# A change to a kernel

A Trainium2 kernel in raw Bass. Each change is traced through the code before it is run; then its result is given, and at the end why.

## The inputs

From the reference program:

~~~python
D_MODEL = 1024
BATCH = 1
SEQ = 512
DEPTH = 2
DEC_BATCH = 1
DEC_SEQ = 64
PAST_LEN = 256
CHUNK = 64
N_A = DEPTH // 2
N_B = DEPTH - N_A
A_HEADS = 16
Q_LORA = 384
KV_LORA = 256
NOPE_DIM = 64
ROPE_DIM = 32
V_DIM = 64
QK_DIM = NOPE_DIM + ROPE_DIM
ROPE_THETA = 10000.0
Q_BLOCK = 128
B_HEADS = 16
B_HEAD_DIM = D_MODEL // B_HEADS
LEFT_CHUNKS = 8
B_WINDOW = LEFT_CHUNKS * CHUNK
REL_CLIP = 128
P_HEADS = 8
N_KEYS = 128
N_EXPERTS = N_KEYS * N_KEYS
P_DKEY = 128
P_HALF = P_DKEY // 2
P_TOPK = 16
PEER_BLOCK = 128
NEG = -1e30
kernel_name = "yoco_mla_band_peer_stream_step"
_drawn_inputs = setup_inputs
def setup_inputs(seed: int = 0) -> dict:
    key = jax.random.key(seed)
    ks = iter(jax.random.split(key, 48))
    def nrm(shape, scale):
        return jax.random.normal(next(ks), shape, jnp.float32) * scale
    def gain(shape):
        return 1.0 + nrm(shape, 0.05)
    D = D_MODEL
    b_cache = min(B_WINDOW, PAST_LEN)
    return {
        "x_prompt": nrm((BATCH, SEQ, D), 1.0),
        "x_sample": nrm((DEC_BATCH, DEC_SEQ, D), 1.0),
        "c_prompt": nrm((BATCH, D), 1.0),
        "c_sample": nrm((DEC_BATCH, D), 1.0),
        "cache_a_ckv": nrm((N_A, DEC_BATCH, PAST_LEN, KV_LORA), 1.0),
        "cache_a_krope": nrm((N_A, DEC_BATCH, PAST_LEN, ROPE_DIM), 1.0),
        "cache_b_k": nrm((DEC_BATCH, b_cache, B_HEADS, B_HEAD_DIM), 1.0),
        "cache_b_v": nrm((DEC_BATCH, b_cache, B_HEADS, B_HEAD_DIM), 1.0),
        "ada_w": nrm((DEPTH, D, 6 * D), 0.5 * D ** -0.5),
        "ada_b": nrm((DEPTH, 6 * D), 0.02),
        "norm_mix_w": gain((DEPTH, D)),
        "norm_ffn_w": gain((DEPTH, D)),
        "a_w_in": nrm((N_A, D, Q_LORA + KV_LORA + ROPE_DIM), D ** -0.5),
        "a_q_lora_norm": gain((N_A, Q_LORA)),
        "a_kv_lora_norm": gain((N_A, KV_LORA)),
        "a_w_uq": nrm((N_A, Q_LORA, A_HEADS * QK_DIM), Q_LORA ** -0.5),
        "a_w_ukv": nrm((N_A, KV_LORA, A_HEADS * (NOPE_DIM + V_DIM)), KV_LORA ** -0.5),
        "a_q_norm": gain((N_A, QK_DIM)),
        "a_k_norm": gain((N_A, QK_DIM)),
        "a_w_o": nrm((N_A, A_HEADS * V_DIM, D), (A_HEADS * V_DIM) ** -0.5),
        "kv_ada_w": nrm((D, 2 * D), 0.5 * D ** -0.5),
        "kv_ada_b": nrm((2 * D,), 0.02),
        "kv_norm_w": gain((D,)),
        "b_w_kv": nrm((D, 2 * B_HEADS * B_HEAD_DIM), D ** -0.5),
        "b_k_norm": gain((B_HEAD_DIM,)),
        "b_w_q": nrm((N_B, D, B_HEADS * B_HEAD_DIM), D ** -0.5),
        "b_q_norm": gain((N_B, B_HEAD_DIM)),
        "b_rel_bias": nrm((N_B, B_HEADS, 2 * REL_CLIP + 1), 0.5),
        "b_w_o": nrm((N_B, B_HEADS * B_HEAD_DIM, D), (B_HEADS * B_HEAD_DIM) ** -0.5),
        "p_w_q": nrm((DEPTH, D, P_HEADS * P_DKEY), D ** -0.5),
        "p_subkeys": nrm((DEPTH, P_HEADS, 2, N_KEYS, P_HALF), P_HALF ** -0.5),
        "p_u": nrm((DEPTH, N_EXPERTS, D), D ** -0.5),
        "p_v": nrm((DEPTH, N_EXPERTS, D), P_HEADS ** -0.5),
    }
def setup_inputs(seed=0):
    import zlib
    import numpy as np
    out = dict(_drawn_inputs(seed))
    spreads = {}
    factors = {'cache_a_krope': 3.75,
     'norm_ffn_w': 2.802,
     'a_q_lora_norm': 8.0,
     'a_q_norm': 8.0,
     'a_k_norm': 8.0,
     'b_q_norm': 8.0,
     'b_rel_bias': 2.943}
    for name, (base, spread) in spreads.items():
        noise = np.random.default_rng([zlib.crc32(name.encode()), seed]).standard_normal(out[name].shape)
        drawn = base * np.exp(spread * noise) if base else spread * noise
        out[name] = __import__('jax').numpy.asarray(drawn.astype(out[name].dtype))
    for name, factor in factors.items():
        out[name] = (out[name] * factor).astype(out[name].dtype)
    return out
~~~

## The kernel

This version passes the check below. Parts that the changes do not touch are left out, as marked.

~~~python
from contextlib import ExitStack
import numpy as np
import concourse.bass as bass
from concourse import mybir
F32 = mybir.dt.float32
U32 = mybir.dt.uint32
ALU = mybir.AluOpType
ACT = mybir.ActivationFunctionType
AX = mybir.AxisListType
D = 1024
C = D // 128
SEQ = 512
DEC = 64
PAST = 256
CHUNK = 64
HEADS = 16
Q_LORA = 384
KV_LORA = 256
NOPE = 64
ROPE = 32
HALF = ROPE // 2
QK = NOPE + ROPE
# ... lines 23 to 26 left out
PH = 8
NKEYS = 128
TOPK = 16
# ... lines 30 to 33 left out
TILES = 5
PT = SEQ // 128
ROWS = [128] * PT + [DEC]
# ... lines 37 to 40 left out
V_SLOTS = 8
STRIDE = 32
WINDOW = 64
EXPERTS = PH * TOPK
COLS = [EXPERTS] * PT + [EXPERTS // 2]
FIRST = 4
STRIP = 512
ORDER = [PT] + list(range(PT))
# ... lines 49 to 51 left out
def build(nc, a, o):
    ctx = ExitStack()
    with ctx:
# ... lines 55 to 57 left out
        def sem(name):
            if name not in sem_names:
                sem_names[name] = ctx.enter_context(nc.semaphore(name))
            return sem_names[name]
        X = sb("X", TILES * D)
        G = sb("G", 2 * D)
        A = sb("A", 43936)
# ... lines 65 to 88 left out
        ringA = [A[:, 22560 + 1792 * b:24352 + 1792 * b] for b in range(2)]
        ringB = [A[:, 22560 + 1152 * b:23712 + 1152 * b] for b in range(2)]
        strips = [A[:, 24864 + STRIP * b:24864 + STRIP * (b + 1)] for b in range(2)]
# ... lines 92 to 103 left out
        cand, rest = temps[:, 0:256], temps[:, D:D + 256]
# ... lines 105 to 113 left out
        soft = A[:, 42272:42400]
# ... lines 115 to 163 left out
        qA_dram = scratch("qA_scratch", TILES, HEADS, QK, 128)
        kA_dram = [scratch("kAp_scratch", HEADS, QK, SEQ), scratch("kAs_scratch", HEADS, QK, PAST + DEC)]
        vA_dram = [scratch("vAp_scratch", C, 128, PT, 128), scratch("vAs_scratch", C, 128, 3, 128)]
        qB_dram = scratch("qB_scratch", TILES, C, 128, 128)
        kB_dram = [scratch("kBp_scratch", C, 128, SEQ), scratch("kBs_scratch", C, 128, DEC)]
        vB_dram = [scratch("vBp_scratch", C, 128, PT, 128), scratch("vBs_scratch", C, DEC, 128)]
        def unit(layer, k):
            return layer * TILES + k
        def u_at(u):
# ... lines 173 to 188 stand in the diff
            n = keys_of(t)
# ... lines 190 to 197 left out
        def pull(side, n=1):
            for _ in range(n):
                next(side, None)
        block = ctx.enter_context(nc.Block())
        @block.sync
        def _(sp):
            def load(dst, src, name, **kw):
                sp.dma_start(dst, src, **kw).then_inc(sem(name), 16)
# ... lines 206 to 209 left out
            with sp.Fori(0, ADA_BLOCKS // 4) as r:
                for b in range(4):
                    sp.wait_ge(sem("ada_freed"), r * 4 + b + 1)
                    sp.dma_start(ada_w[b], a["ada_w"][bass.ds(r * 4 + b, 1), :, :].rearrange("a p (c n) -> (a p) c n", c=C)).then_inc(sem(f"ada_w{b}_loaded"), 16)
# ... lines 214 to 222 left out
            sp.wait_ge(sem("ada_freed"), ADA_BLOCKS + 2)
            load(w_in, a["w_in"].rearrange("(p c) n -> p c n", c=C), "w_in_loaded")
            sp.wait_ge(sem("ada_freed"), ADA_BLOCKS + 4)
# ... lines 226 to 228 left out
            sp.wait_ge(sem("mods_summed"), ADA_BLOCKS + 4)
            load(mod_dram.rearrange("s j n -> s (j n)"), ada_bias, "mods_stored")
            sp.wait_ge(sem("mods_stored"), 16)
# ... lines 232 to 235 left out
            def store_keys_A(kind, k):
# ... lines 237 to 239 left out
                sp.wait_ge(sem("v_copied"), n + 1)
                load(vA_dram[s][:, 0:r, b, :].rearrange("g p n -> p g n"), Vst[0:r, :].rearrange("p (g n) -> p g n", g=C), "vA_stored")
                sp.wait_ge(sem("keysT_copied"), n + 1)
                load(kA_dram[s][:, :, 128 * b:128 * b + r].rearrange("h p n -> p h n"), KTst[0:QK, :, 0:r], "kA_stored")
            for k in range(2):
                if k == 1:
                    sp.wait_ge(sem("keys_normed"), 1)
                    sp.wait_ge(sem("keys_multiplied"), 1)
# ... lines 248 to 250 left out
            for i, t in enumerate(ORDER):
                r = ROWS[t]
                sp.wait_ge(sem("latents_normed"), i + 1)
                ckv, kr = (o["ckv_p"][rows_of(t), :], o["kr_p"][rows_of(t), :]) if t < PT else (o["ckv_s"], o["kr_s"])
# ... lines 255 to 257 left out
                sp.wait_ge(sem("qT_copied"), i + 1)
                load(qA_dram[t, :, :, 0:r].rearrange("h p n -> p h n"), qT[0:QK, :, 0:r], "qA_stored")
# ... lines 260 to 301 stand in the diff
                if layer == 0:
                    sp.wait_ge(sem("vA_stored"), 16 * len(KEYS_A))
                    sp.wait_ge(sem("kA_stored"), 16 * len(KEYS_A))
# ... lines 305 to 320 stand in the diff
                    break
                sp.wait_ge(sem("mixed"), TILES)
                gate_row(G_mix, "mix1", 1, "mix_gate_loaded")
                load(rows_r[:, 0:2 * BD], a["bqk"].partition_broadcast(128), "bqk_loaded")
                sp.wait_ge(sem("pq_multiplied"), 2 * TILES)
                load(w_k, a["w_kv"][:, 0:D].rearrange("(p c) n -> p c n", c=C), "w_k_loaded")
                sp.wait_ge(sem("experts_added"), TILES)
# ... lines 328 to 332 left out
                for i, t in enumerate(ORDER):
                    r = ROWS[t]
                    dk, dv = (o["bk_p"][rows_of(t), :], o["bv_p"][rows_of(t), :]) if t < PT else (o["bk_s"][PAST - DEC:, :], o["bv_s"][PAST - DEC:, :])
                    sp.wait_ge(sem("bk_normed"), i + 1)
                    load(dk, kn_b[0:r, :], "bk_stored")
                    sp.wait_ge(sem("bv_copied"), i + 1)
# ... lines 339 to 341 left out
                    sp.wait_ge(sem("bkT_copied"), i + 1)
                    load(kB_dram[0][:, :, rows_of(t)].rearrange("g p n -> p g n") if t < PT else kB_dram[1].rearrange("g p n -> p g n"),
                         kTst[:, :, 0:r], "kB_stored")
                    sp.wait_ge(sem("bqT_copied"), i + 1)
                    load(qB_dram[t, :, :, 0:r].rearrange("g p n -> p g n"), qTst[:, :, 0:r], "qB_stored")
                sp.wait_ge(sem("bq_turned"), TILES)
                for name in ("bk_stored", "bv_stored", "vB_stored", "kB_stored", "qB_stored"):
                    sp.wait_ge(sem(name), 16 * TILES)
            for k, t in enumerate(ORDER):
                sp.wait_ge(sem("experts_added"), unit(1, k) + 1)
                load(o["y_p"][rows_of(t), :] if t < PT else o["y_s"], xt[t][0:ROWS[t], :], "y_stored")
            sp.wait_ge(sem("y_stored"), 16 * TILES)
            sp.wait_ge(sem("kept_past_stored"), 32)
        @block.tensor
        def _(pe):
# ... lines 357 to 370 left out
            with pe.Fori(0, ADA_BLOCKS // 4) as g:
                for b in range(4):
                    pe.wait_ge(sem("mods_summed"), g * 4 + b + 1)
                    pe.wait_ge(sem(f"ada_w{b}_loaded"), (g + 1) * 16)
# ... lines 375 to 402 left out
            for i, t in enumerate(ORDER):
# ... lines 404 to 426 left out
                for h in range(HEADS):
                    ins = pe.transpose(P[0:QK, h // 4, (h % 4) * 128:(h % 4) * 128 + r], qn[0:r, h, :], ident[0:r, 0:r])
# ... lines 429 to 431 left out
            def attention(layer, k):
                t, u = ORDER[k], unit(layer, k)
# ... lines 434 to 444 stand in the diff
                            ring = ringA[pair % 2][0:QK, :]
                            lhs = ring[:, 1536 + 128 * (i % 2):1536 + 128 * (i % 2) + r]
                            rhs = ring[:, 512 * (i % 2):512 * (i % 2) + nk]
                        else:
                            ring = ringB[pair % 2][64 * (i % 2):64 * (i % 2) + 64, :]
                            lhs, rhs = ring[:, 1024:1024 + r], ring[:, 0:nk]
                        masked = layer == 0 and t < PT
                        ins = pe.matmul(P[0:r, n % 2, 0:nk], lhs, rhs, start=True, stop=not masked, skip_group_check=True)
                        if masked:
# ... lines 454 to 461 stand in the diff
                        for b, size in enumerate(bl):
# ... lines 463 to 471 stand in the diff
                        V = (ringA[pair % 2][:, 1024:1536] if layer == 0 else ringB[pair % 2][:, 512:1024]).rearrange("p (b n) -> p b n", n=128)
                        p0 = 64 * (h % 2)
                        for b, size in enumerate(bl):
# ... lines 475 to 483 stand in the diff
            def out_chunk(layer, k, c):
                t, u = ORDER[k], unit(layer, k)
                r, pair = ROWS[t], C * u + c
# ... lines 487 to 493 stand in the diff
                ins.then_inc(sem("out_chunks"), 1)
            def select(layer, k):
                t, u = ORDER[k], unit(layer, k)
                turn_norm(f"ffn{layer}", t)
                pe.wait_ge(sem("hT_ready"), norm_at[f"ffn{layer}", t] + 1)
                for c in range(C):
                    ins = pe.transpose(P[:, 2 + c // 4, (c % 4) * 128:(c % 4) * 128 + 128], hT[:, c, :], ident[:, :])
# ... lines 501 to 506 stand in the diff
                    ins.then_inc(sem("pq_multiplied"), 1)
                    yield
                pe.wait_ge(sem("pq_copied"), u + 1)
                pe.wait_ge(sem("h_row_ready"), u + 1)
                for c in range(C):
                    ins = pe.transpose(P[:, c // 4, (c % 4) * 128:(c % 4) * 128 + 128], qsb[:, c * 128:(c + 1) * 128], ident[:, :])
                ins.then_inc(sem("pq_turned"), 1)
                yield
                pe.wait_ge(sem("pqT_copied"), u + 1)
                pe.wait_ge(sem("skT_loaded"), 16 * (layer + 1))
                for g in range(2 * PH):
                    h, half = g // 2, g % 2
                    ins = pe.matmul(P[:, 2 + 2 * (h // 4) + half, (h % 4) * 128:(h % 4) * 128 + 128],
                                    qTp[64 * half:64 * half + 64, h, :], skT[64 * half:64 * half + 64, h, :], start=True, stop=True,
                                    skip_group_check=True)
                ins.then_inc(sem("key_scores_ready"), 1)
                yield
# ... lines 524 to 529 stand in the diff
                    for i in range(2):
# ... lines 531 to 533 left out
            def turn_weights(layer, k):
                t, u = ORDER[k], unit(layer, k)
                pe.wait_ge(sem("weights_ready"), u + 1)
                if t < PT:
                    ins = pe.transpose(P[:, 3, 0:128], weight[:, 0:128], ident[:, :])
                else:
                    for i in range(2):
# ... lines 541 to 583 stand in the diff
                r = ROWS[t]
# ... lines 585 to 610 left out
                ins.then_inc(sem("bq_turned"), 1)
# ... lines 612 to 619 stand in the diff
            step = Chain(act, "act_steps")
            row_sum = stat[:, 32:48]
            def squares(kind, t):
                r, k = ROWS[t], ORDER.index(t)
# ... lines 624 to 627 left out
                done, count = {"mix0": ("mixed", 0), "ffn0": ("mixed", k + 1), "mid": ("experts_added", k + 1), "ffn1": ("mixed", TILES + k + 1)}[kind]
# ... lines 629 to 633 left out
            act.activation(cT[:, 2 * C:4 * C], cT[:, 0:2 * C], ACT.Exp, scale=-1.0).then_inc(sem("c_exp"), 1)
            act.wait_ge(sem("eps_ready"), 1)
            def keys_A(kind, k):
# ... lines 637 to 648 left out
                act.activation(stat[0:r, 48:64], stat[0:r, 32:48], ACT.Sqrt, scale=1.0 / QK, bias=eps[0:r, :]).then_inc(sem("keys_rms"), 1)
# ... lines 650 to 653 left out
            for i, t in enumerate(ORDER):
# ... lines 655 to 673 left out
                act.activation(stat[0:r, 80:96], stat[0:r, 64:80], ACT.Sqrt, scale=1.0 / QK, bias=eps[0:r, :]).then_inc(sem("q_rms"), 1)
                act.wait_ge(sem("q_turned"), i + 1)
                for b in range(4):
                    ins = act.copy(qT[0:QK, 4 * b:4 * b + 4, 0:r], P[0:QK, b, :].rearrange("p (c n) -> p c n", c=4)[:, :, 0:r])
                ins.then_inc(sem("qT_copied"), 1)
# ... lines 679 to 685 stand in the diff
                        if n >= 2:
                            act.wait_ge(sem("probs_turned"), n - 1)
# ... lines 688 to 695 stand in the diff
                        full = sum(size == 128 for size in bl)
                        src = P[:, 2, :].rearrange("p (b n) -> p b n", n=128)
                        ins = act.copy(probT[m % 2][:, 0:full, 0:r], src[:, 0:full, 0:r])
# ... lines 699 to 706 stand in the diff
                            act.wait_ge(sem("out_chunks"), C * u)
                        act.copy(oT[:, c, 0:r], P[:, 3, 0:r]).then_inc(sem("heads_copied"), 1)
                    yield
            def select(layer, k):
                t, u = ORDER[k], unit(layer, k)
                squares(f"ffn{layer}", t)
                act.wait_ge(sem("h_turned_back"), u + 1)
                for b in range(2):
# ... lines 715 to 721 stand in the diff
                    act.wait_ge(sem("pq_multiplied"), 2 * u + b + 1)
                    ins = act.copy(qsb[:, 512 * b:512 * b + 512], P[:, 4 + b, :])
                ins.then_inc(sem("pq_copied"), 1)
                act.wait_ge(sem("pq_turned"), u + 1)
                act.wait_ge(sem("out_chunks"), C * (u + 1))
                for b in range(2):
                    ins = act.copy(qTp[:, 4 * b:4 * b + 4, :], P[:, b, :].rearrange("p (c n) -> p c n", c=4))
                ins.then_inc(sem("pqT_copied"), 1)
                act.wait_ge(sem("key_scores_ready"), u + 1)
# ... lines 731 to 742 stand in the diff
                act.wait_ge(sem("dots_done"), u_at(u) + n)
# ... lines 744 to 761 stand in the diff
                r = ROWS[t]
# ... lines 763 to 786 left out
                for b in range(2):
# ... lines 788 to 795 stand in the diff
            step = Chain(dve, "dve_steps")
# ... lines 797 to 799 left out
            def divide(kind, t):
                r, i = ROWS[t], norm_at[kind, t]
# ... lines 802 to 879 left out
            for i, t in enumerate(ORDER):
# ... lines 881 to 894 left out
                dve.tensor_reduce(stat[0:r, 64:80], qT_r[0:r, 0:HEADS * QK].rearrange("p (h e) -> p h e", h=HEADS), AX.X, ALU.add).then_inc(sem("q_squares_summed"), 1)
# ... lines 896 to 903 left out
                rotate(qn, r, t if t < PT else 2).then_inc(sem("q_normed"), 1)
                dve.wait_ge(sem("q_normed"), i + 1)
                copy_keys_A("new", t)
            def attention(layer, k):
                t, u = ORDER[k], unit(layer, k)
                r, nk = ROWS[t], keys_of(t)
                for i in range(HEADS + 1):
                    n = u * HEADS + i
                    if i:
                        m = n - 1
                        dve.wait_ge(sem("probs_ready"), m + 1)
                        if m >= 2:
                            dve.wait_ge(sem("probs_turned"), m - 1)
                        step(dve.reciprocal(stat[0:r, 18:19], row_sum[0:r, i - 1:i]))
                        dve.tensor_scalar(turner[m % 2][0:r, 0:r], ident[0:r, 0:r], stat[0:r, 18:19], None, ALU.mult)\
                           .then_inc(sem("turner_ready"), 1)
                    if i < HEADS:
                        dve.wait_ge(sem("scores_ready"), n + 1)
                        peak = stat[0:r, 16 + n % 2:17 + n % 2]
                        if layer == 0:
                            if n >= 2:
                                dve.wait_ge(sem("probs_ready"), n - 1)
                            dve.tensor_reduce(peak, P[0:r, n % 2, 0:nk], AX.X, ALU.max, negate=True).then_inc(sem("max_ready"), 1)
                        else:
                            m = n - TILES * HEADS
                            off = STRIP - nk if t < PT else 128
                            dve.wait_ge(sem("probs_turned"), n - 1)
                            dve.wait_ge(sem(f"strip{m % 2}_loaded"), 16 * (m // 2 + 1))
                            dve.tensor_tensor_reduce(probs[n % 2][0:r, 0:nk], P[0:r, n % 2, 0:nk], strips[m % 2][0:r, off:off + nk], -1.0, -LOWEST,
                                                     ALU.add, ALU.min, peak).then_inc(sem("max_ready"), 1)
                    yield
                dve.wait_ge(sem("out_chunks"), C * (u + 1))
                dve.wait_ge(sem("mix_gate_loaded"), 16 * (MIX_GATES[u] + 1))
                step(dve.tensor_tensor(xn[0:r, :].rearrange("p (b n) -> p b n", b=2), P[0:r, 4:6, :],
                                       G_mix[0:r, :].rearrange("p (b n) -> p b n", b=2), ALU.mult))
                dve.tensor_tensor(xt[t][0:r, :], xt[t][0:r, :], xn[0:r, :], ALU.add).then_inc(sem("mixed"), 1)
                dve.wait_ge(sem("mixed"), u + 1)
                yield
# ... lines 942 to 957 left out
            def decode(layer, k, group):
# ... lines 959 to 961 left out
                sf = soft[:, at].rearrange("p (h k) -> p h k", h=n)
                dve.tensor_tensor(sf, best[:, lo:hi, :], bc(best[:, lo:hi, 0:1], [128, n, TOPK]), ALU.subtract).then_inc(sem("best_shifted"), 1)
# ... lines 964 to 990 left out
                mine = slice(lo * TOPK // every, hi * TOPK // every)
                dve.tensor_scalar(expert[u % 2][:, mine], chosen[:, mine], 2.0, None, ALU.mult).then_inc(sem("experts_chosen"), 1)
                dve.wait_ge(sem("best_exp"), 2 * u + group + 1)
                step(dve.tensor_reduce(stat[:, 24:24 + n], sf, AX.X, ALU.add))
                step(dve.reciprocal(stat[:, 24:24 + n], stat[:, 24:24 + n]))
                for p, e, off, every in parts:
                    ins = dve.tensor_tensor(gate[u % 2][p:e, lo * TOPK // every:hi * TOPK // every].rearrange("p (h k) -> p h k", h=n),
                                            soft[p:e, at].rearrange("p (h k) -> p h k", h=n)[:, :, off:TOPK:every],
# ... lines 999 to 1006 stand in the diff
                turned(kind, t)
                ins = modulate(kind, t, hT)
                if t == PT:
                    step(ins)
# ... lines 1011 to 1017 stand in the diff
                    yield from decode(layer, k, group)
            def dot(layer, k, j):
                u = unit(layer, k)
# ... lines 1021 to 1025 left out
            def list_rows(layer, k):
# ... lines 1027 to 1034 left out
                ins.then_inc(sem("expertsT_ready"), 1)
            def weigh(layer, k):
                t, u = ORDER[k], unit(layer, k)
# ... lines 1038 to 1040 left out
            def spread_weights(layer, k):
                t, u = ORDER[k], unit(layer, k)
                dve.wait_ge(sem("weights_turned"), u + 1)
# ... lines 1044 to 1050 stand in the diff
                        spread_piece(layer, k, piece)
                else:
                    for i in range(2):
                        at = slice(64 * i, 64 * i + 64)
                        ins = dve.tensor_copy(spread_at[at, :, 31].rearrange("p (m j) -> p m j", j=2), P[at, 2 + i, 0:64].rearrange("p (j m) -> p m j", m=STRIDE))
                    ins.then_inc(sem("weights_spread"), 4)
# ... lines 1057 to 1081 stand in the diff
                            list_rows(layer, k)
                        elif j == 1 and k:
                            weigh(layer, k - 1)
                        elif j == 3:
# ... lines 1086 to 1088 left out
                                add_experts(layer, k - 2)
                        elif k >= 2 and j == 46:
# ... lines 1091 to 1099 stand in the diff
                add_experts(layer, TILES - 2)
# ... lines 1101 to 1108 stand in the diff
                sums, rms = stat[0:r, columns:columns + 16], stat[0:r, columns + 16:columns + 32]
# ... lines 1110 to 1146 left out
                ins.then_inc(sem("bkT_copied"), 1)
# ... lines 1148 to 1155 stand in the diff
            def gather_u(layer, k, j):
                u = unit(layer, k)
# ... lines 1158 to 1163 left out
            def gather_v(layer, k, i):
                t, u = ORDER[k], unit(layer, k)
                js = ROWS[t] // STRIDE
# ... lines 1167 to 1173 stand in the diff
            for layer in range(2):
                pool.wait_ge(sem("q_turned" if layer == 0 else "bq_turned"), TILES)
                pool.memset(spread, 0.0).then_inc(sem("spread_zeroed"), 1)
                for k in range(TILES + 1):
                    us = COLS[ORDER[k]] if k < TILES else 0
                    vs = ROWS[ORDER[k - 1]] if k else 0
                    for j in range(max(us, vs)):
                        for i in range(us * j // max(us, vs), us * (j + 1) // max(us, vs)):
                            if i in (0, us // 2):
                                pool.wait_ge(sem("experts_chosen"), 2 * unit(layer, k) + (1 if i == 0 else 2))
                            gather_u(layer, k, i)
                        for i in range(vs * j // max(us, vs), vs * (j + 1) // max(us, vs)):
                            if i == 0:
                                pool.wait_ge(sem("expertsT_ready"), unit(layer, k - 1) + 1)
# ... lines 1188 to 1192 left out
def kernel(x_prompt, x_sample, c_prompt, c_sample, cache_a_ckv, cache_a_krope, cache_b_k, cache_b_v,
# ... lines 1194 to 1212 left out
    strips = np.stack([ext[:, 127 - q:127 - q + STRIP] for q in range(128)], axis=1)
# ... lines 1214 to 1243 left out
~~~

## The check

Each version is built for the chip and then run in the instruction-level simulator with its race detector on. The run must end, and the outputs must be finite and agree with the reference within bounds. A version can fail by a data race, a semaphore race, a deadlock, NaN or inf, wrong values, a read of memory that it has not written, or a refusal by the build. The simulator fills memory that was never written with NaN and refuses most reads of bytes that still belong to an earlier tile.

## Change 1, to the kernel above

~~~diff
--- before.py
+++ after.py
@@ -173,16 +173,12 @@
             return sum(COLS[ORDER[i % TILES]] for i in range(u))
         def v_at(u):
             return sum(ROWS[ORDER[i % TILES]] for i in range(u))
-        def groups_before(at):
-            u = 0
-            while v_at(u + 1) <= at:
-                u += 1
-            return STRIDE * u + (at - v_at(u)) // (ROWS[ORDER[u % TILES]] // STRIDE)
-        def loads_of(pair):
-            layer, t = pair // C // TILES, ORDER[pair // C % TILES]
-            return (3 if t < PT else 4) if layer == 0 else (3 if t < PT else 5)
-        def loaded(pair):
-            return 16 * sum(loads_of(p) for p in range(pair % 2, pair + 1, 2))
+        def groups_at(u):
+            return v_at(u) // 2
+        def keys_loaded(pair):
+            return 16 * sum(3 if p // C == 5 and ORDER[0] == PT else 2 for p in range(pair % 2, pair + 1, 2))
+        def values_loaded(pair):
+            return 16 * sum(1 if ORDER[p // C % TILES] < PT else 2 for p in range(pair % 2, pair + 1, 2))
         def keys_of(t):
             return 128 * (t + 1) if t < PT else PAST + DEC
         def blocks_of(t):
@@ -260,42 +256,65 @@
             def attention(layer, k):
                 t, u = ORDER[k], unit(layer, k)
                 r, nk, s = ROWS[t], keys_of(t), seq_of(t)
-                for g in range(C):
+                def keys(g):
                     pair = C * u + g
                     if pair >= 2:
-                        sp.wait_ge(sem("values_summed"), 2 * (pair - 1))
-                    name = f"pair{pair % 2}_loaded"
+                        sp.wait_ge(sem("scores_ready"), 2 * (pair - 1))
+                    name = f"keys{pair % 2}_loaded"
                     if layer == 0:
                         ring = ringA[pair % 2]
                         load(ring[0:QK, 0:1024].rearrange("p (h n) -> p h n", h=2)[:, :, 0:nk],
                              kA_dram[s][2 * g:2 * g + 2, :, 0:nk].rearrange("h p n -> p h n"), name)
-                        V = ring[:, 1024:1536].rearrange("p (b n) -> p b n", n=128)
+                        load(ring[0:QK, 1536:1792].rearrange("p (h n) -> p h n", h=2)[:, :, 0:r],
+                             qA_dram[t, 2 * g:2 * g + 2, :, 0:r].rearrange("h p n -> p h n"), name)
+                        return
+                    ring = ringB[pair % 2]
+                    load(ring[:, 1024:1024 + r], qB_dram[t, g, :, 0:r], name)
+                    if t < PT:
+                        load(ring[:, 0:nk], kB_dram[0][g, :, 0:nk], name)
+                    else:
+                        load(ring[:, 0:PAST], a["past_kT"][128 * g:128 * g + 128, :], name)
+                        load(ring[:, PAST:PAST + DEC], kB_dram[1][g, :, :], name)
+                def values(g):
+                    pair = C * u + g
+                    if pair >= 2:
+                        sp.wait_ge(sem("values_summed"), 2 * (pair - 1))
+                    name = f"values{pair % 2}_loaded"
+                    V = (ringA[pair % 2][:, 1024:1536] if layer == 0 else ringB[pair % 2][:, 512:1024]).rearrange("p (b n) -> p b n", n=128)
+                    if layer == 0:
                         full = nk // 128
                         load(V[:, 0:full, :], vA_dram[s][g, :, 0:full, :], name)
                         if nk % 128:
                             load(V[0:DEC, full, :], vA_dram[s][g, 0:DEC, full, :], name)
-                        load(ring[0:QK, 1536:1792].rearrange("p (h n) -> p h n", h=2)[:, :, 0:r],
-                             qA_dram[t, 2 * g:2 * g + 2, :, 0:r].rearrange("h p n -> p h n"), name)
+                    elif t < PT:
+                        load(V[:, 0:t + 1, :], vB_dram[0][g, :, 0:t + 1, :], name)
                     else:
-                        ring = ringB[pair % 2]
-                        V = ring[:, 512:1024].rearrange("p (b n) -> p b n", n=128)
-                        if t < PT:
-                            load(ring[:, 0:nk], kB_dram[0][g, :, 0:nk], name)
-                            load(V[:, 0:t + 1, :], vB_dram[0][g, :, 0:t + 1, :], name)
-                        else:
-                            load(ring[:, 0:PAST], a["past_kT"][128 * g:128 * g + 128, :], name)
-                            load(ring[:, PAST:PAST + DEC], kB_dram[1][g, :, :], name)
-                            load(V[:, 0:2, :], a["past_v"].rearrange("(b p) n -> p b n", p=128)[:, :, 128 * g:128 * g + 128], name)
-                            load(V[0:DEC, 2, :], vB_dram[1][g, :, :], name)
-                        load(ring[:, 1024:1024 + r], qB_dram[t, g, :, 0:r], name)
-                        for h in (2 * g, 2 * g + 1):
-                            m = k * HEADS + h
-                            if m >= 2:
-                                sp.wait_ge(sem("max_ready"), TILES * HEADS + m - 1)
-                            load(strips[m % 2], a["bias_strips"][h], f"strip{m % 2}_loaded")
+                        load(V[:, 0:2, :], a["past_v"].rearrange("(b p) n -> p b n", p=128)[:, :, 128 * g:128 * g + 128], name)
+                        load(V[0:DEC, 2, :], vB_dram[1][g, :, :], name)
+                def biases(g):
+                    for h in (2 * g, 2 * g + 1):
+                        m = k * HEADS + h
+                        if m >= 2:
+                            sp.wait_ge(sem("max_ready"), TILES * HEADS + m - 1)
+                        load(strips[m % 2], a["bias_strips"][h], f"strip{m % 2}_loaded")
+                def out_rows(g):
+                    pair = C * u + g
                     if pair >= 2:
                         sp.wait_ge(sem("out_chunks"), pair - 1)
                     load(w_o[pair % 2], a["w_oA" if layer == 0 else "w_oB"][128 * g:128 * g + 128, :], f"w_o{pair % 2}_loaded")
+                keys(0)
+                if layer == 1:
+                    biases(0)
+                keys(1)
+                values(0)
+                for g in range(C):
+                    if g + 2 < C:
+                        keys(g + 2)
+                    if g + 1 < C:
+                        if layer == 1:
+                            biases(g + 1)
+                        values(g + 1)
+                    out_rows(g)
             def gate_row(dst, kind, s, name):
                 load(dst, mod_dram[s, GATE[kind], :].partition_broadcast(128), name)
             for layer in range(2):
@@ -305,16 +324,16 @@
                     sp.wait_ge(sem("qA_stored"), 16 * TILES)
                     sp.wait_ge(sem("lat_stored"), 32 * TILES)
                     sp.wait_ge(sem("q_turned"), TILES)
-                attention(layer, 0)
                 load(w_pq, a["p_w_q"][layer].rearrange("(p c) n -> p c n", c=C), "w_pq_loaded")
                 load(skT, a["skT"][layer], "skT_loaded")
+                attention(layer, 0)
                 if layer == 0:
                     gate_row(G_ffn, "ffn0", 1, "ffn_gate_loaded")
                 sp.wait_ge(sem("mixed"), unit(layer, 0) + 1)
                 gate_row(G_mix, f"mix{layer}", 0, "mix_gate_loaded")
                 for k in range(1, TILES):
                     attention(layer, k)
-                    if k == 3:
+                    if k == 4:
                         sp.wait_ge(sem("experts_added"), unit(layer, 0) + 1)
                         gate_row(G_ffn, f"ffn{layer}", 0, "ffn_gate_loaded")
                 if layer == 1:
@@ -434,11 +453,11 @@
                 r, nk, bl = ROWS[t], keys_of(t), blocks_of(t)
                 if u:
                     pe.wait_ge(sem("scores_copied"), u)
-                for i in range(HEADS + 2):
+                for i in range(HEADS + 3):
                     n = u * HEADS + i
                     if i < HEADS:
                         pair = n // 2
-                        pe.wait_ge(sem(f"pair{pair % 2}_loaded"), loaded(pair))
+                        pe.wait_ge(sem(f"keys{pair % 2}_loaded"), keys_loaded(pair))
                         if n >= 2:
                             pe.wait_ge(sem("probs_ready"), n - 1)
                         if layer == 0:
@@ -454,8 +473,8 @@
                             ins = pe.matmul(P[0:r, n % 2, nk - CHUNK:nk], masks[:, 0:128], masks[:, 128:128 + CHUNK],
                                             start=False, stop=True, skip_group_check=True)
                         ins.then_inc(sem("scores_ready"), 1)
-                    if 1 <= i <= HEADS:
-                        m = n - 1
+                    if 2 <= i < HEADS + 2:
+                        m = n - 2
                         pe.wait_ge(sem("turner_ready"), m + 1)
                         if m:
                             pe.wait_ge(sem("probs_copied"), m)
@@ -463,9 +482,11 @@
                             ins = pe.matmul(P[0:size, 2, b * 128:b * 128 + r], probs[m % 2][0:r, b * 128:b * 128 + size],
                                             turner[m % 2][0:r, 0:r], start=True, stop=True, skip_group_check=True)
                         ins.then_inc(sem("probs_turned"), 1)
-                    if i >= 2:
-                        m, h = n - 2, i - 2
+                    if i >= 3:
+                        m, h = n - 3, i - 3
                         pair = m // 2
+                        if h % 2 == 0:
+                            pe.wait_ge(sem(f"values{pair % 2}_loaded"), values_loaded(pair))
                         pe.wait_ge(sem("probs_copied"), m + 1)
                         if pair and h % 2 == 0:
                             pe.wait_ge(sem("heads_copied"), pair)
@@ -475,9 +496,8 @@
                             ins = pe.matmul(P[p0:p0 + 64, 3, 0:r], V[0:size, b, p0:p0 + 64], probT[m % 2][0:size, b, 0:r],
                                             start=(b == 0), stop=(b == len(bl) - 1), skip_group_check=True)
                         ins.then_inc(sem("values_summed"), 1)
-                    if i >= 4 and i % 2 == 0:
-                        c = (i - 4) // 2
-                        out_chunk(layer, k, c)
+                    if i >= 5 and i % 2 == 1:
+                        out_chunk(layer, k, (i - 5) // 2)
                     yield
                 out_chunk(layer, k, C - 1)
                 yield
@@ -487,7 +507,7 @@
                 pe.wait_ge(sem("heads_copied"), pair + 1)
                 pe.wait_ge(sem(f"w_o{pair % 2}_loaded"), 16 * (pair // 2 + 1))
                 if u and c == 0:
-                    pe.wait_ge(sem("expertsT_ready"), u)
+                    pe.wait_ge(sem("expertsT_ready"), u - 1 if k else u)
                 for b in range(2):
                     ins = pe.matmul(P[0:r, 4 + b, :], oT[:, c, 0:r], w_o[pair % 2][:, 512 * b:512 * b + 512],
                                     start=(c == 0), stop=(c == C - 1), skip_group_check=True)
@@ -501,6 +521,8 @@
                 ins.then_inc(sem("h_turned_back"), 1)
                 yield
                 pe.wait_ge(sem("w_pq_loaded"), 16 * (layer + 1))
+                if u:
+                    pe.wait_ge(sem("expertsT_ready"), u)
                 for b in range(2):
                     for c in range(C):
                         ins = pe.matmul(P[:, 4 + b, :], hT[:, c, :], w_pq[:, c, 512 * b:512 * b + 512], start=(c == 0), stop=(c == C - 1))
@@ -524,6 +546,7 @@
             def turn_experts(layer, k):
                 t, u = ORDER[k], unit(layer, k)
                 pe.wait_ge(sem("experts_chosen"), 2 * u + 2)
+                pe.wait_ge(sem("mixed"), min(u + 2, TILES * (layer + 1)))
                 if t < PT:
                     ins = pe.transpose(P[:, 4, 0:128], chosen[:, 0:128], ident[:, :])
                 else:
@@ -541,43 +564,53 @@
                         at = slice(64 * i, 64 * i + 64)
                         ins = pe.matmul(P[at, 2 + i, 0:64], weight[at, 0:64], ident[at, at], start=True, stop=True, skip_group_check=True)
                 ins.then_inc(sem("weights_turned"), 1)
-            def add_values(layer, k, m):
+            def add_values(layer, k, g):
                 t, u = ORDER[k], unit(layer, k)
                 js = ROWS[t] // STRIDE
-                if m % 8 == 0:
-                    pe.wait_ge(sem("weights_spread"), 4 * u + m // 8 + 1)
-                for j in range(js):
+                m, j0 = 2 * g // js, 2 * g % js
+                if g % 16 == 0:
+                    pe.wait_ge(sem("weights_spread"), 4 * u + g // 16 + 1)
+                for j in (j0, j0 + 1):
                     at = v_at(u) + m * js + j
                     pe.wait_ge(sem(f"v{at % V_SLOTS}_gathered"), 16 * (at // V_SLOTS + 1))
                 for b in range(2):
-                    for j in range(js):
+                    for j in (j0, j0 + 1):
                         at = v_at(u) + m * js + j
                         w = STRIDE * ((m * js + j) % WINDOW) + STRIDE - 1 - m
                         ins = pe.matmul(Y[32 * j:32 * j + 32, b, :], spread[:, w:w + STRIDE], v_slot[at % V_SLOTS][:, 512 * b:512 * b + 512],
                                         start=(m == 0), stop=(m == STRIDE - 1), skip_group_check=True)
                 ins.then_inc(sem("values_added"), 1)
             def side(layer, k):
-                if k < TILES:
-                    yield from attention(layer, k)
-                    yield from select(layer, k)
+                if k + 1 < TILES:
+                    yield from select(layer, k + 1)
+                if k + 2 < TILES:
+                    yield from attention(layer, k + 2)
             def experts(layer):
+                for _ in attention(layer, 0):
+                    pass
+                for _ in select(layer, 0):
+                    pass
+                for _ in attention(layer, 1):
+                    pass
                 turn_experts(layer, 0)
                 for k in range(TILES + 1):
-                    rest = side(layer, k + 1)
+                    rest = side(layer, k)
                     if k:
-                        u = unit(layer, k - 1)
+                        u, groups = unit(layer, k - 1), ROWS[ORDER[k - 1]] // 2
                         turn_weights(layer, k - 1)
                         if u:
                             pe.wait_ge(sem("experts_added"), u)
-                        for m in range(STRIDE):
-                            add_values(layer, k - 1, m)
-                            pull(rest, 2)
+                        for g in range(groups):
+                            add_values(layer, k - 1, g)
+                            e = EXPERTS * (g + 1) // groups
+                            if e <= 16:
+                                pull(rest, EXPERTS // groups // 2)
+                            elif e >= 24 and e % 4 == 0:
+                                pull(rest)
                     for _ in rest:
                         pass
                     if k + 1 < TILES:
                         turn_experts(layer, k + 1)
-            for _ in side(0, 0):
-                pass
             experts(0)
             turn_norm("mid", ORDER[0])
             for i, t in enumerate(ORDER):
@@ -612,8 +645,6 @@
             pe.wait_ge(sem("bkT_copied"), TILES)
             pe.wait_ge(sem("bqT_copied"), TILES)
             pe.wait_ge(sem("bv_copied"), TILES)
-            for _ in side(1, 0):
-                pass
             experts(1)
         @block.scalar
         def _(act):
@@ -679,7 +710,7 @@
             def attention(layer, k):
                 t, u = ORDER[k], unit(layer, k)
                 r, nk, bl = ROWS[t], keys_of(t), blocks_of(t)
-                for i in range(HEADS + 2):
+                for i in range(HEADS + 4):
                     n = u * HEADS + i
                     if i < HEADS:
                         act.wait_ge(sem("max_ready"), n + 1)
@@ -688,8 +719,8 @@
                         src, sign = (P[0:r, n % 2, 0:nk], 1.0) if layer == 0 else (probs[n % 2][0:r, 0:nk], -1.0)
                         act.activation(probs[n % 2][0:r, 0:nk], src, ACT.Exp, scale=sign, bias=stat[0:r, 16 + n % 2:17 + n % 2],
                                        accum_out=row_sum[0:r, i:i + 1]).then_inc(sem("probs_ready"), 1)
-                    if 1 <= i <= HEADS:
-                        m = n - 1
+                    if 2 <= i < HEADS + 2:
+                        m = n - 2
                         act.wait_ge(sem("probs_turned"), m + 1)
                         if m >= 2:
                             act.wait_ge(sem("values_summed"), m - 1)
@@ -699,8 +730,8 @@
                         if full < len(bl):
                             ins = act.copy(probT[m % 2][0:bl[-1], full, 0:r], src[0:bl[-1], full, 0:r])
                         ins.then_inc(sem("probs_copied"), 1)
-                    if i >= 3 and i % 2 == 1:
-                        c = (i - 3) // 2
+                    if i >= 5 and i % 2 == 1:
+                        c = (i - 5) // 2
                         act.wait_ge(sem("values_summed"), u * HEADS + 2 * c + 2)
                         if c == 0 and u:
                             act.wait_ge(sem("key_scores_ready"), u)
@@ -715,7 +746,6 @@
                     ins = act.copy(hrow[u % 2].rearrange("n (p c) -> n c p", c=C)[:, 4 * b:4 * b + 4, :],
                                    P[:, 2 + b, :].rearrange("n (c p) -> n c p", c=4))
                 ins.then_inc(sem("h_row_ready"), 1)
-                yield
                 if u:
                     act.wait_ge(sem("experts_chosen"), 2 * u)
                 for b in range(2):
@@ -731,12 +761,11 @@
                 for b in range(4):
                     ins = act.copy(scores_r[:, 512 * b:512 * b + 512], P[:, 2 + b, :])
                 ins.then_inc(sem("scores_copied"), 1)
-                yield
-                for group in range(2):
-                    act.wait_ge(sem("best_shifted"), 2 * u + group + 1)
-                    sf = soft[:, 0:FIRST * TOPK] if group == 0 else soft[:, FIRST * TOPK:]
-                    act.activation(sf, sf, ACT.Exp).then_inc(sem("best_exp"), 1)
-                    yield
+            def choose_exp(layer, k, group):
+                u = unit(layer, k)
+                act.wait_ge(sem("best_shifted"), 2 * u + group + 1)
+                sf = soft[:, 0:FIRST * TOPK] if group == 0 else soft[:, FIRST * TOPK:]
+                act.activation(sf, sf, ACT.Exp).then_inc(sem("best_exp"), 1)
             def weigh(layer, k):
                 t, u = ORDER[k], unit(layer, k)
                 n = COLS[t]
@@ -744,18 +773,27 @@
                 if u:
                     act.wait_ge(sem("weights_spread"), 4 * u)
                 act.activation(active[:, 0:n], dots[u % 2][:, 0:n], ACT.Gelu_apprx_tanh).then_inc(sem("gelu_ready"), 1)
-            def side(layer, k):
-                if k < TILES:
-                    yield from attention(layer, k)
-                    yield from select(layer, k)
+            def choose_beside(layer, k, at):
+                if k + 1 < TILES:
+                    rest = attention(layer, k + 1)
+                    pull(rest, at)
+                    choose_exp(layer, k, 0)
+                    for _ in rest:
+                        pass
+                else:
+                    choose_exp(layer, k, 0)
+                choose_exp(layer, k, 1)
             def experts(layer):
+                for _ in attention(layer, 0):
+                    pass
+                select(layer, 0)
+                choose_beside(layer, 0, 8)
                 for k in range(TILES + 1):
                     if k:
                         weigh(layer, k - 1)
-                    for _ in side(layer, k + 1):
-                        pass
-            for _ in side(0, 0):
-                pass
+                    if k + 1 < TILES:
+                        select(layer, k + 1)
+                        choose_beside(layer, k + 1, 8)
             experts(0)
             squares("mid", ORDER[0])
             for i, t in enumerate(ORDER):
@@ -788,8 +826,6 @@
                     ins = act.copy(qTst[:, 4 * b:4 * b + 4, 0:r], P[:, 2 + b, :].rearrange("p (c n) -> p c n", c=4)[:, :, 0:r])
                 ins.then_inc(sem("bqT_copied"), 1)
             act.wait_ge(sem("qB_stored"), 16 * TILES)
-            for _ in side(1, 0):
-                pass
             experts(1)
         @block.vector
         def _(dve):
@@ -999,8 +1035,8 @@
                                             bc(stat[p:e, 24:24 + n].unsqueeze(2), [e - p, n, TOPK // every]), ALU.mult)
                 step(ins)
                 yield
-            def select(layer, k):
-                t, u = ORDER[k], unit(layer, k)
+            def prepare(layer, k):
+                t = ORDER[k]
                 kind = f"ffn{layer}"
                 divide(kind, t)
                 yield
@@ -1011,7 +1047,8 @@
                     ins = dve.tensor_copy(hT[:, :, DEC:2 * DEC], hT[:, :, 0:DEC])
                 ins.then_inc(sem("hT_ready"), 1)
                 yield
-                dve.wait_ge(sem("scores_copied"), u + 1)
+            def choose(layer, k):
+                dve.wait_ge(sem("scores_copied"), unit(layer, k) + 1)
                 for group in range(2):
                     for h in range(4 * group, 4 * group + 4):
                         yield from choose_head(h)
@@ -1044,7 +1081,7 @@
                 if k == 0:
                     dve.wait_ge(sem("spread_zeroed"), layer + 1)
                 if u:
-                    dve.wait_ge(sem("values_added"), STRIDE * u)
+                    dve.wait_ge(sem("values_added"), groups_at(u))
                 if t < PT:
                     step(dve.tensor_copy(weightT, P[:, 3, 0:128]))
                     for piece in range(2):
@@ -1057,25 +1094,37 @@
             def spread_piece(layer, k, piece):
                 u = unit(layer, k)
                 if piece >= 2:
-                    dve.wait_ge(sem("values_added"), STRIDE * u + 8 * (piece - 1))
+                    dve.wait_ge(sem("values_added"), groups_at(u) + 16 * (piece - 1))
                 half = piece % 2
                 dve.tensor_copy(spread_at[:, 32 * half:32 * half + 32, 31].rearrange("p (m j) -> p m j", j=4),
                                 weightT.rearrange("p (j m) -> p m j", m=STRIDE)[:, 8 * piece:8 * piece + 8, :]).then_inc(sem("weights_spread"), 1)
             def add_experts(layer, k):
                 t, u = ORDER[k], unit(layer, k)
                 r = ROWS[t]
-                dve.wait_ge(sem("values_added"), STRIDE * (u + 1))
+                dve.wait_ge(sem("values_added"), groups_at(u + 1))
                 dve.wait_ge(sem("ffn_gate_loaded"), 16 * (MIX_GATES[u] + 1))
                 step(dve.tensor_tensor(hot[0:r, :].rearrange("p (b n) -> p b n", b=2), Y[0:r, :, :],
                                        G_ffn[0:r, :].rearrange("p (b n) -> p b n", b=2), ALU.mult))
                 dve.tensor_tensor(xt[t][0:r, :], xt[t][0:r, :], hot[0:r, :], ALU.add).then_inc(sem("experts_added"), 1)
-            def side(layer, k):
-                if k < TILES:
-                    yield from attention(layer, k)
-                    yield from select(layer, k)
             def experts(layer):
+                for _ in attention(layer, 0):
+                    pass
+                for _ in prepare(layer, 0):
+                    pass
+                picks, heads = choose(layer, 0), attention(layer, 1)
+                pull(heads, 2)
+                for _ in range(16):
+                    pull(picks, 2)
+                    pull(heads)
+                for _ in picks:
+                    pass
+                for _ in heads:
+                    pass
                 for k in range(TILES):
-                    t, rest = ORDER[k], side(layer, k + 1)
+                    t = ORDER[k]
+                    ready = prepare(layer, k + 1) if k + 1 < TILES else iter(())
+                    picks = choose(layer, k + 1) if k + 1 < TILES else iter(())
+                    heads = attention(layer, k + 2) if k + 2 < TILES else iter(())
                     for j in range(COLS[t]):
                         dot(layer, k, j)
                         if j == 0:
@@ -1091,9 +1140,21 @@
                             spread_piece(layer, k - 1, 2)
                         elif k >= 2 and j == 78:
                             spread_piece(layer, k - 1, 3)
-                        if j >= 6 and j % 2 == 0:
-                            pull(rest)
-                    for _ in rest:
+                        if j in (5, 8):
+                            pull(ready)
+                        if k == 0:
+                            if j >= 24:
+                                pull(picks)
+                                if j % 3 == 0:
+                                    pull(heads)
+                        elif j >= 24:
+                            if j % 8 in (0, 3, 6):
+                                pull(picks)
+                            if j >= 28 and j % 4 == 0:
+                                pull(heads)
+                    for _ in picks:
+                        pass
+                    for _ in heads:
                         pass
                 weigh(layer, TILES - 1)
                 spread_weights(layer, TILES - 1)
@@ -1101,8 +1162,6 @@
                 for piece in (2, 3):
                     spread_piece(layer, TILES - 1, piece)
                 add_experts(layer, TILES - 1)
-            for _ in side(0, 0):
-                pass
             experts(0)
             dve.wait_ge(sem("experts_added"), TILES)
             def head_norm(r, i, name, banks, squared, columns, dst, w):
@@ -1148,8 +1207,6 @@
             dve.wait_ge(sem("bk_stored"), 16 * TILES)
             dve.wait_ge(sem("kB_stored"), 16 * TILES)
             dve.wait_ge(sem("bq_turned"), TILES)
-            for _ in side(1, 0):
-                pass
             experts(1)
         @block.gpsimd
         def _(pool):
@@ -1167,7 +1224,7 @@
                 at = v_at(u) + i
                 n = STRIDE * (i % js) + i // js
                 if at >= V_SLOTS:
-                    pool.wait_ge(sem("values_added"), groups_before(at - V_SLOTS) + 1)
+                    pool.wait_ge(sem("values_added"), (at - V_SLOTS) // 2 + 1)
                 table = a[f"uv{layer}"].rearrange("e (x n) -> (e x) n", x=2)
                 pool.indirect_dma_start(v_slot[at % V_SLOTS], None, table,
                                         bass.IndirectOffsetOnAxis(ap=expertT[u % 3][:, n:n + 1], axis=0)).then_inc(sem(f"v{at % V_SLOTS}_gathered"), 16)
~~~

### Trace

1. Hunks in the diff's order.
- Helpers: `groups_at` (two V rows per group), and `keys_loaded` and `values_loaded` in place of `loaded`.
- sync `attention`: the pair load splits into `keys`, `values`, `biases`, `out_rows`, on `keys{0,1}_loaded` and `values{0,1}_loaded`. The w_pq and skT loads move ahead of attention(layer, 0), and the FFN gate load moves to k == 4.
- tensor `attention`: probability turning lags scores by 2 instead of 1 and values by 3, with 19 trips. The `expertsT_ready` wait in `out_chunk` is relaxed, with waits added in `select` and `turn_experts`.
- tensor `add_values` works in two-row groups. `side` becomes select(k+1) then attention(k+2), so attention runs one tile further ahead.
- scalar: 20 trips. `choose_exp` is taken out of `select` and placed by `choose_beside(layer, k, 8)`.
- vector: `select` becomes `prepare` and `choose`. `experts` interleaves dots(k), prepare(k+1), choose(k+1) and attention(k+2).
- gpsimd: the slot wait counts groups of two.

2. Load counts. Layer 0 `keys` issues 2 loads, K and Q. In layer 1 a prompt tile issues 2 and the decode tile 3: Q, past, new. The decode tile is ORDER[0], unit 5, and `p // C == 5` gives 3 there. `values`: a prompt tile issues 1; the decode tile has nk = 320, so 2 full blocks and a tail, 2 loads; layer 1 decode also 2. Pair 0 therefore waits for 32 on keys0 and 32 on values0, and both sums match.

3. Is a K ring slot overwritten early? `keys(2)` waits `scores_ready` ≥ 2*(2-1) = 2, the increments after heads 0 and 1, which are all the users of pair 0's K and Q. `values(2)` waits `values_summed` ≥ 2. Queue order: keys 0, 1, values 0, then keys 2, values 1, w_o 0. keys(2) needs scores 0 and 1, which need only keys 0. No cycle appears here.

4. The tensor lag inside one attention. Trip i issues scores n after `probs_ready` ≥ n-1, then turns m = n-2 into bank 2 after `turner_ready` ≥ n-1 and `probs_copied` ≥ n-2. Scalar writes probs[n%2] after `probs_turned` ≥ n-1, that is, after n-2 is turned, which tensor issues in trip i behind scores n. Vector's layer 1 write of probs[n%2] carries the same wait. Last trips: i = 17 turns head 15, i = 18 sums head 15; out chunks 0..6 come at i = 5..17, and chunk 7 after the loop. Scalar copies chunk c at i = 2c+5, so chunk 7 at i = 19, the last of its 20 trips. Consistent.

5. V groups. Prompt tile: js = 4, 64 groups, m = 2g//4, j0 = 0 or 2. Decode tile: js = 2, 32 groups, m = g, j0 = 0. Row at = v_at + 2g and the next one, so group (at - 8)//2 + 1 frees the slot, since every v_at is even. For a prompt tile a spread piece covers 8 values of m, or 16 groups, matching `g // 16` and `16 * (piece - 1)`. The decode tile waits at g = 0 and 16, and its single spread adds 4. This closes.

6. PSUM banks 4 and 5. Attention(1)'s first out chunk waits `expertsT_ready` ≥ 0 only, yet select(0) put pq and key scores there. The out chunk also waits `heads_copied`, issued by scalar after select(0)'s copies of those banks and the `key_scores_ready` wait. `turn_experts(0)` now waits `mixed` ≥ 2, reached once vector has read attention(1)'s output. Ordered.

7. The new cross-engine order, scalar against vector. Scalar's `choose_beside(layer, k, 8)` runs 8 trips of attention(k+1), then `choose_exp(layer, k, 0)`, then `for _ in rest: pass`, then `choose_exp(layer, k, 1)`. So the second `best_exp` of tile k is issued only after all 20 trips of attention(k+1). Trip 15 waits `max_ready` ≥ n+1 for head 15, which vector's attention issues in its sixteenth step (i = 15). Trip 17 waits `probs_turned` for head 15, which needs `turner_ready` from vector's step i = 16. Vector's `decode` holds `dve.wait_ge(sem("best_exp"), 2 * u + group + 1)`. Does vector always run step 16 of the heads before the group 1 wait?

8. Start-up: choose(0) beside attention(1). `pull(heads, 2)` gives i = 0, 1; the sixteen rounds then pull picks twice and heads once, so i = 16 falls in round 15, behind 30 picks. The group 1 wait must lie beyond pick 30, and group 0's `best_shifted` by pick 16, before step i = 9. The yields of `choose_head` and most of `decode` are left out, so this place stays open.

9. Tiles k = 1 and 2 (128 columns): heads at j = 28, 32, ..., so i = 16 at j = 92; picks at j % 8 in (0, 3, 6) from 24, 26 of them by then. Again it depends on unseen yields.

10. k = 0, choose(1) beside attention(2). `COLS[ORDER[0]]` = COLS[4] = 128 // 2 = 64, so j runs 0..63. Heads are pulled at `j % 3 == 0` from 24: 24, 27, ..., 63, which is 14 pulls, steps i = 0..13. Picks are pulled at each of the 40 values j = 24..63. After the loop comes `for _ in picks:` and only afterwards `for _ in heads:`. Whatever the number of yields, choose(1) is exhausted, its group 1 decode included, before heads reaches i = 14.

11. Follow it with u = 1. Vector waits `best_exp` ≥ 2*1 + 1 + 1 = 4, with attention(2) at most through i = 13: `max_ready` stands at 2*16 + 14 = 46. Scalar increments `best_exp` to 4 in `choose_exp(0, 1, 1)`, behind attention(2) run to its end. There trip i = 14 waits `max_ready` ≥ 2*16 + 15 = 47. Vector's queue is in order, so step i = 14 cannot pass the wait. Each engine waits for the other. No other printed line increments `best_exp`; tensor's scores do not supply `max_ready`.

12. Could group 0 block earlier? In k = 0, head step 7 comes at j = 45, behind pick 22. Scalar needs `max_ready` for head 7 before its first `choose_exp`, so a group 0 `best_exp` wait at or before pick 22 already stops there. The outcome is the same kind, at the latest in step 11.

13. Remaining places. The early w_pq and skT loads reuse memory whose layout is left out. In layer 0 they stand behind the printed `qA_stored` and `q_turned` waits. In layer 1 the printed `bq_turned` and store waits precede them. No race follows from the printed lines.

14. Weighing: the loads, group counts and lagged pipeline hold. The cycle between `best_exp` on vector and `max_ready` on scalar, in layer 0 at the drain of `picks` after tile 0's dots, is met on every schedule, and needs none of the unseen yields. A race over unseen aliases earlier on is only possible. The forecast is a deadlock.

Verdict before the run: it deadlocks (chance of passing: 4 in 100).

### Result

The version deadlocked.

~~~text
DeadlockException: Deadlock detected!
simulate(): machine quiescent with 16 timeline(s) still parked — deadlock:
  Core 0: DVE waits for ACT, ACT waits for DVE.
  The program has branches, so an instruction said to be still to come may never run.
  Core 0: DVE is stuck at I-11678 (TensorReduce, kernel.py:1030): best_exp (Sem216) is 2 and must be >= 3. ACT I-9071 (Activation, kernel.py:768) would add 1, but comes 5 instructions after I-9063, where ACT is stuck; 17 more instructions would add to it.
  Core 0: ACT is stuck at I-9063 (EventSemaphore, just before kernel.py:720): max_ready (Sem160) is 39 and must be >= 40. DVE I-11713 (TensorReduce, kernel.py:962) would add 1, but comes 23 instructions after I-11678, where DVE is stuck; 120 more instructions would add to it.
  Core 0: PL is stuck at I-18195 (RegisterMove, just before kernel.py:1219): dots_done (Sem217) is 44 and must be >= 45. DVE I-27344 (ISA, kernel.py:1061) would add 1, but comes 5 instructions after I-11678, where DVE is stuck; 1107 more instructions would add 
~~~

## Trying a fix

Step 12 holds: vector awaits `best_exp` 3 (has 2) in pick 20, j = 43; scalar awaits `max_ready` 40 (has 39), head step 7 at j = 45. Step 11's group 1 cycle follows. Heads need a faster pace. Tensor's `e <= 16` outruns tile k = 2's V slots; it needs delay.

~~~diff
--- before.py
+++ after.py
@@ -604,5 +604,5 @@
                             add_values(layer, k - 1, g)
                             e = EXPERTS * (g + 1) // groups
-                            if e <= 16:
+                            if e <= 12:
                                 pull(rest, EXPERTS // groups // 2)
                             elif e >= 24 and e % 4 == 0:
@@ -1146,5 +1146,5 @@
                             if j >= 24:
                                 pull(picks)
-                                if j % 3 == 0:
+                                if j % 2 == 0:
                                     pull(heads)
                         elif j >= 24:
~~~

At k = 0 step i now falls at j = 24 + 2i: step 7 at 38, step 16 at 56, before pick 20 at 43 and likely pick 40 at 63. At k = 2 eight V slots let dots reach e + 8; `e <= 12` puts trip i at e = 20 + 4i, exactly vector's step j = 28 + 4i. The epilogue at j = 96 meets the final chunk at e = 96. The margin is zero there, and unseen aliases remain a risk, but a pass is likelier. Chance of passing: 73 in 100.

The patched version passed the check.

The run confirms that the patched version ends with agreeing values; no chip ran it. `j % 2 == 0` cures the fault by putting vector's head steps ahead of its waits, so scalar keeps its order. "Pick 40 at 63" rests on left-out yields. No run separated `e <= 12` from the other line, but the printed lines show a second cycle at k = 2. With `e <= 16`, `select` takes five pulls and attention trip 2 comes at e = 16, where tensor waits for the turner of vector's step 1, at j = 32. Pool is held at V row 24, which needs the ninth group of `values_added`, so dots end at j = 24. With `e <= 12`, trip 0 comes at e = 12, not 20, and trip i at e = 20 + 4i only from i = 1. From i = 2 to 17, a trip waits for the turner of vector's step i - 1, at j = 24 + 4i, while dots can reach 28 + 4i; an odd trip from 5 to 15 also waits in `out_chunk` for scalar's trip i, and so for vector's step i at j = 28 + 4i, with no margin. The final chunk at e = 96 needs no vector step after j = 92, so the margin there is not zero. It gives up two early pulls of tensor's `side`.

## Why change 1 failed

Two in-order queues that each interleave the same two generators need orders that agree: before an engine waits for the other, it must have issued all that the other needs to get there. In the kernel before change 1 each engine finished `attention` before its choice, so no such crossing existed. The Trainium skill's page "TensorE: Matmul & The Clock Gate" describes the ScalarE and VectorE queues as strict FIFO, and its page "Debugging Trainium Hangs" names unsatisfiable semaphore waits as a cause. A chip would hang too.

The trace in hindsight. Steps 7 and 10 to 12 decided it: step 7 named the `best_exp`/`max_ready` pair, and step 12 gave the case that occurred, "at or before pick 22".

Step 14 is false in "at the drain of `picks` after tile 0's dots": vector stopped inside the loop, with 44 dots done. Step 11's `best_exp` value, 4, belongs to a second, later cycle that was not reached, where `max_ready` would stand at 45 against 46; in the patched version head step 16 comes at j = 56, inside the loop and ahead of the drain. Steps 5 and 14 checked the V group counts but not tensor's pulls against the eight V slots, and so missed the cycle at k = 2.

Step 8's start-up doubt is settled: `best_exp` reached 2, so both groups of tile 0 passed. The passing run also shows that the places left open in steps 9 and 13 hold in the patched version.

To carry over. When two in-order engines each interleave the same two generators, list for each pull how far the other must have come, and do this for every tile whose length or pull ratio differs. Count as well how far the ring slots that one engine frees let the other go.
